# A change to a kernel

A Trainium2 kernel in raw Bass. Each change is traced through the code before it is run; then its result is given, and at the end why.

## The inputs

From the reference program:

~~~python
D_MODEL = 1024
BATCH = 1
SEQ = 512
DEPTH = 2
D_MIX = D_MODEL
RET_HEADS = 8
RET_DK = 64
RET_DV = 64
RET_CHUNK = 128
ROPE_BASE = 10000.0
NSA_HEADS = 8
NSA_KV_HEADS = 2
NSA_GROUP = NSA_HEADS // NSA_KV_HEADS
NSA_DH = 64
CMP_BLOCK = 32
CMP_STRIDE = 16
CMP_HIDDEN = 4 * NSA_DH
SLC_BLOCK = 64
SLC_TOPN = 16
WINDOW = 512
Q_BLOCK = 128
D_FF = 2816
CONV_WIDTH = 3
RMS_EPS = 1e-6
SEL_FORCE = 1e3
NEG_INF = -1e30
IN_SPLITS = (RET_HEADS * RET_DK, RET_HEADS * RET_DK, RET_HEADS * RET_DV, RET_HEADS * RET_DV, NSA_HEADS * NSA_DH, 6 * NSA_KV_HEADS * NSA_DH, 3 * NSA_HEADS)
IN_COLS = 2 * RET_HEADS * RET_DK + 2 * RET_HEADS * RET_DV + NSA_HEADS * NSA_DH + 6 * NSA_KV_HEADS * NSA_DH + 3 * NSA_HEADS
kernel_name = 'hybrid_retnet_nsa_convffn_sandwich'
_drawn_inputs = setup_inputs
def setup_inputs(seed: int = 0) -> dict:
    key = jax.random.key(seed)
    ks = jax.random.split(key, 24)
    nrm = lambda k, shape, s: jax.random.normal(k, shape, jnp.float32) * s
    gain = lambda k: 1.0 + 0.05 * jax.random.normal(k, (DEPTH, D_MODEL), jnp.float32)
    L = CMP_BLOCK * NSA_DH
    return {
        'x': nrm(ks[0], (BATCH, SEQ, D_MODEL), 1.0),
        'ln_mix_pre': gain(ks[1]),
        'ln_mix_post': gain(ks[2]),
        'ln_ffn_pre': gain(ks[3]),
        'ln_ffn_post': gain(ks[4]),
        'w_in': nrm(ks[5], (DEPTH, D_MODEL, IN_COLS), D_MODEL ** -0.5),
        'w_out': nrm(ks[6], (DEPTH, D_MIX, D_MODEL), D_MIX ** -0.5),
        'cmp_k_pos': nrm(ks[7], (DEPTH, CMP_BLOCK, NSA_DH), 0.1),
        'cmp_k_w1': nrm(ks[8], (DEPTH, L, CMP_HIDDEN), L ** -0.5),
        'cmp_k_b1': nrm(ks[9], (DEPTH, CMP_HIDDEN), 0.01),
        'cmp_k_w2': nrm(ks[10], (DEPTH, CMP_HIDDEN, NSA_DH), CMP_HIDDEN ** -0.5),
        'cmp_k_b2': nrm(ks[11], (DEPTH, NSA_DH), 0.01),
        'cmp_v_pos': nrm(ks[12], (DEPTH, CMP_BLOCK, NSA_DH), 0.1),
        'cmp_v_w1': nrm(ks[13], (DEPTH, L, CMP_HIDDEN), L ** -0.5),
        'cmp_v_b1': nrm(ks[14], (DEPTH, CMP_HIDDEN), 0.01),
        'cmp_v_w2': nrm(ks[15], (DEPTH, CMP_HIDDEN, NSA_DH), CMP_HIDDEN ** -0.5),
        'cmp_v_b2': nrm(ks[16], (DEPTH, NSA_DH), 0.01),
        'ffn_w_up': nrm(ks[17], (DEPTH, D_MODEL, 2 * D_FF), D_MODEL ** -0.5),
        'ffn_conv_w': nrm(ks[18], (DEPTH, CONV_WIDTH, 2 * D_FF), CONV_WIDTH ** -0.5),
        'ffn_conv_b': nrm(ks[19], (DEPTH, 2 * D_FF), 0.01),
        'ffn_w_down': nrm(ks[20], (DEPTH, D_FF, D_MODEL), D_FF ** -0.5),
    }
def setup_inputs(seed=0):
    import zlib
    import numpy as np
    out = dict(_drawn_inputs(seed))
    spreads = {}
    factors = {'cmp_k_pos': 6.716,
     'cmp_k_b1': 64.0,
     'cmp_k_b2': 64.0,
     'cmp_v_b1': 8.0,
     'cmp_v_b2': 4.471,
     'ffn_conv_b': 4.197}
    for name, (base, spread) in spreads.items():
        noise = np.random.default_rng([zlib.crc32(name.encode()), seed]).standard_normal(out[name].shape)
        drawn = base * np.exp(spread * noise) if base else spread * noise
        out[name] = jnp.asarray(drawn.astype(out[name].dtype))
    for name, factor in factors.items():
        out[name] = (out[name] * factor).astype(out[name].dtype)
    return out
~~~

## The kernel

This version passes the check below. Parts that the changes do not touch are left out, as marked.

~~~python
from contextlib import ExitStack
import numpy as np
import concourse.bass as bass
from concourse import mybir
F32 = mybir.dt.float32
F32R = mybir.dt.float32r
BF16 = mybir.dt.bfloat16
ACT = mybir.ActivationFunctionType
ALU = mybir.AluOpType
AXX = mybir.AxisListType.X
P = 128
DEPTH, SEQ, D = 2, 512, 1024
T = SEQ // P
KD = D // P
RH, DK = 8, 64
NH, NKV, DH = 8, 2, 64
G = NH // NKV
CB, CS = 32, 16
NC = (SEQ - CB) // CS + 1
NCP = 32
HID = 4 * DH
FF = 2816
KF = FF // P
EPS = 1e-6
# ... lines 25 to 31 stand in the diff
RING = 6
QUAD = 4
C_T = 0
C_TV = C_T + 16
NTV = 2 * NKV * DH + 3 * NH
C_MIX = C_TV + 4
MIXED = [("f", 0), ("f", 1), ("k", 0), ("k", 1), ("k", 2), ("f", 2), ("k", 3), ("f", 3), ("v", 0), ("v", 1), ("f", 4),
         ("v", 2), ("v", 3), ("f", 5), ("f", 6), ("f", 7)]
C_AT = {what: C_MIX + n for n, what in enumerate(MIXED)}
C_WO = C_MIX + len(MIXED)
# ... lines 42 to 50 left out
O_ID = O_DE + 4
O_CA = O_ID + P
O_CM = O_CA + P
O_II = O_CM + T * NCP
# ... lines 55 to 58 left out
Q_B2K = Q_W2 + 4 * DH
Q_CV = Q_B2K + 2
NPAR = Q_CV + 2 * KF * 4
MIDDLE = [("turn", 0), ("first", 0), ("score", 0), ("second", 0), ("zb", 0), ("out", 0),
          ("turn", 1), ("first", 1), ("score", 1), ("norm", 0), ("second", 1), ("zb", 1), ("out", 1), ("k", 0),
# ... lines 64 to 72 stand in the diff
        def sb(name, shape, dt=F32, stack=ctx):
            return stack.enter_context(nc.sbuf_tensor(name, shape, dt))
        sems = {}
        def sem(name, per_layer, start=0):
            s = ctx.enter_context(nc.semaphore(name))
            sems[name] = (s, per_layer, start)
            return s
        def upto(s, layer, count):
            per, start = next((n, f) for q, n, f in sems.values() if q is s)
            assert count + start > 0, s
            return layer * per + (count + start)
# ... lines 84 to 92 left out
            raw = sb("raw", [P, RING, CW], F32, as_loaded)
        w_lo = sb("w_lo", [P, RING, CW], F32R)
# ... lines 95 to 98 left out
        par = sb("par", [P, NPAR])
        b2v = sb("b2v", [NCP, DH])
        gate = sb("gate", [P, T, 3 * NH])
# ... lines 102 to 112 left out
        s_bias = sb("s_bias", [P, SB, G])
        s_sum = sb("s_sum", [P, SB, G])
        s_rec = sb("s_rec", [P, SB, G])
        minus_one = sb("minus_one", [P, 2])
        gate_inv = sb("gate_inv", [P, T, 3 * NH])
        c_stat = sb("c_stat", [P, NH * T])
        c_rec = sb("c_rec", [P, NH * T])
        VS = sb("VS", [P, T, 2 * NKV, 2 * DH], F32R)
        KcH = sb("KcH", [P, NKV * NCP], F32R)
        KcL = sb("KcL", [P, NKV * NCP], F32R)
        VcS = sb("VcS", [NCP, NKV, 2 * DH], F32R)
        kcf = sb("kcf", [DH, NKV * NCP])
        vcf = sb("vcf", [NCP, NKV, DH])
# ... lines 126 to 152 left out
            QS = sb("QS", [P, NH, SEQ], F32R, mixer)
            E = sb("E", [P, EB, G, SEQ], F32, mixer)
            cE = sb("cE", [P, NKV, T * G, NCP], F32, mixer)
# ... lines 156 to 160 left out
        bank = ctx.enter_context(nc.psum_tensor("bank", [P, 8, 512], F32))
# ... lines 162 to 171 left out
        r32 = lambda ap: ap.bitcast(F32)
# ... lines 173 to 176 left out
        w_used = sem("w_used", NCH)
# ... lines 178 to 201 left out
        inv_ready = sem("inv_ready", 1)
# ... lines 203 to 208 left out
        kc_done = sem("kc_done", 1)
        vc_done = sem("vc_done", 1)
        kc_f = sem("kc_f", 1)
        kc_h = sem("kc_h", 2)
        kc_l = sem("kc_l", 2)
        vc_f = sem("vc_f", 1)
        vc_h = sem("vc_h", 1)
        vc_l = sem("vc_l", 1)
        qk_turned = sem("qk_turned", 8)
        qk_copied = sem("qk_copied", 8)
        qx_ready = sem("qx_ready", 4)
        st_done = sem("st_done", 8)
        st_masked = sem("st_masked", 8)
# ... lines 222 to 230 left out
        y_l = sem("y_l", 4)
        k_h = sem("k_h", 8)
        k_l = sem("k_l", 8)
# ... lines 234 to 251 stand in the diff
        pt_done = sem("pt_done", NI)
# ... lines 253 to 255 left out
        oa_done = sem("oa_done", T * NKV)
        of_done = sem("of_done", 2 * T * NKV)
        oh_done = sem("oh_done", T * NKV)
        ol_done = sem("ol_done", T * NKV)
# ... lines 260 to 264 left out
        gh = sem("gh", KF)
# ... lines 266 to 283 stand in the diff
        UNIT_ITEMS = []
        for n, (i, g, b) in enumerate(UNITS):
            at = len(ITEMS)
# ... lines 287 to 291 left out
        FIRST_OF_V = {v: min(k for k, it in enumerate(ITEMS) if it[1] == v) for v in range(T * NKV)}
        LAST_OF_V = {v: max(k for k, it in enumerate(ITEMS) if it[1] == v) for v in range(T * NKV)}
        last_turn = lambda n: max(k for k, it in enumerate(ITEMS) if it[0] == n)
        E_AT, E_AFTER, last_user, slot, room = [], [], {}, -1, 0
        for n, (i, g, b) in enumerate(UNITS):
            width = P * (i + 1)
            if room < width or 2 * width > SEQ:
                slot, room, after = (slot + 1) % EB, SEQ, last_user.get((slot + 1) % EB)
            E_AT.append((slot, SEQ - room))
# ... lines 301 to 311 stand in the diff
        RS_RET = lambda n: 2 * n
# ... lines 313 to 345 left out
        SQ_AT, RS_AT, XS_AT, XC_AT = {}, {}, {}, {}
# ... lines 347 to 427 left out
        def _(pool):
# ... lines 429 to 465 left out
            pool.wait_ge(lo_ready, 4)
# ... lines 467 to 473 stand in the diff
                        pool.wait_ge(head_sum, upto(head_sum, l, n + 1))
                        if n:
                            pool.wait_ge(y_step, upto(y_step, l, 2 * n))
# ... lines 477 to 503 stand in the diff
                    for unit, p in pairs_at(k - 2):
                        scale(unit, p)
# ... lines 506 to 514 left out
        def _(act):
            def hi(layer, c):
                s = slot_of(layer, c)
                act.wait_ge(raw_loaded[s], 16 * ((layer * NCH + c) // RING + 1))
                nc.scalar.activation(w_hi[:, s, :], raw_slot(s), ACT.Copy).then_inc(hi_ready, 1)
            def square(tau, what, t, out, src):
                at = SQ_AT[tau, what, t]
                if at > 1:
                    act.wait_ge(sq_done, at - 1)
# ... lines 524 to 569 left out
            for l in range(DEPTH):
# ... lines 571 to 598 left out
                def out_squares(n):
# ... lines 600 to 602 left out
                    nc.scalar.activation(osq[:], bank[:, 6, :], ACT.Square, scale=2.0 * DK ** -0.5).then_inc(osq_ready, 1)
# ... lines 604 to 609 left out
                def hidden(s):
                    act.wait_ge(hid_turned, upto(hid_turned, l, s + 1))
                    for m in range(2):
                        nc.scalar.activation(hid[:, s, m, :], bank[:, 0, HID + m * 64:HID + (m + 1) * 64],
                                             ACT.Gelu_apprx_tanh,
                                             bias=par[:, Q_B1 + 2 * s + m:Q_B1 + 2 * s + m + 1])\
                            .then_inc(hid_ready, 1)
                def keys_first(f):
                    chunk_used(act, l, C_AT["f", f])
                    for g in range(NKV):
                        for half in range(2):
                            nc.scalar.activation(KH[half * DH:(half + 1) * DH, 2 * (f - 2) + g, :],
                                                 bank[g * DH:(g + 1) * DH, F_BANK[f], :], ACT.Copy).then_inc(k_h, 1)
                def queries_first(f):
# ... lines 624 to 630 stand in the diff
                        turned_copies(n)
# ... lines 632 to 635 left out
                    if what == "hidden":
                        hidden(n)
                    if what == "keep":
                        (keys_first if n < 4 else queries_first)(n)
                    if what in ("k", "v", "second"):
# ... lines 641 to 674 stand in the diff
                    act.wait_ge(pt_done, upto(pt_done, l, k + 1))
# ... lines 676 to 681 left out
                def out_first(v):
# ... lines 683 to 685 left out
                    nc.scalar.activation(o_a[:], bank[0:DH, O_BANK(v), :], ACT.Copy).then_inc(oa_done, 1)
# ... lines 687 to 691 left out
                for k in range(NI + 4):
                    if k + 1 in WO_CHUNK_AT:
                        hi(l, WO_CHUNK_AT[k + 1])
                    if k < NI:
# ... lines 696 to 706 stand in the diff
                    if k - 3 in LAST_OF_V.values():
# ... lines 708 to 713 left out
                def conv_first(it, p, s, first=False):
# ... lines 715 to 720 left out
                    nc.scalar.activation(cv[:, p, s, :], bank[:, u, :], ACT.Identity,
                                         bias=w2[:, col:col + 1, 3], scale=w2[:, col:col + 1, 2])\
# ... lines 723 to 749 left out
        def _(dve):
            def minus(out, a, b):
                return nc.vector.tensor_tensor(out, a, b, ALU.subtract)
# ... lines 753 to 806 left out
            for l in range(DEPTH):
# ... lines 808 to 898 left out
                def z_build(s):
# ... lines 900 to 904 left out
                    for half in range(2):
                        rows = slice(half * DH, (half + 1) * DH)
                        for g in range(NKV):
                            src = bank[g * DH:(g + 1) * DH, s, :].rearrange("p (c m a) -> p m a c", m=8, a=2)
                            for m8 in range(2):
                                pos = par[rows, Q_POS + 16 * s + 8 * m8:Q_POS + 16 * s + 8 * m8 + 8]
                                nc.vector.tensor_tensor(
                                    zf[rows, 8 * m8:8 * m8 + 8, g, 0:NC], src[:, :, half, m8:m8 + NC],
                                    pos.unsqueeze(2).broadcast_to([DH, 8, NC]), ALU.add).then_inc(z_step, 1)
                def z_rest(s):
                    dve.wait_ge(z_step, upto(z_step, l, 1 + 8 * (s + 1)))
                    dve.wait_ge(z_h, upto(z_h, l, s + 1))
                    minus(zs[:, :, 1, :], zf[:].rearrange("p m g c -> p m (g c)"), r32(zs[:, :, 0, :])).then_inc(z_l, 1)
                def keys_rest(f):
                    dve.wait_ge(k_h, upto(k_h, l, 4 * (f - 1)))
                    for g in range(NKV):
                        for half in range(2):
                            rows = slice(half * DH, (half + 1) * DH)
                            minus(KL[rows, 2 * (f - 2) + g, :], bank[g * DH:(g + 1) * DH, F_BANK[f], :],
                                  r32(KH[rows, 2 * (f - 2) + g, :])).then_inc(k_l, 1)
# ... lines 925 to 932 stand in the diff
                        turned(n)
# ... lines 934 to 947 left out
                    if what in ("k", "v") and n == 3:
# ... lines 949 to 951 left out
                            dve.wait_ge(hid_turned, upto(hid_turned, l, 1))
# ... lines 953 to 1013 stand in the diff
                    minus(pt_l[0:rows, k % 2, :], bank[0:rows, PT_BANK(k), :], r32(pt_h[0:rows, k % 2, :]))\
                        .then_inc(ptl, 1)
                def out_sum(v):
# ... lines 1017 to 1020 left out
                    for m in range(2):
                        view = lambda ap: ap.rearrange("p (a b c) -> p a b c", a=2, b=2)[:, :, m, :]
                        nc.vector.tensor_tensor(o_f[m * DH:(m + 1) * DH, :, :],
# ... lines 1024 to 1053 stand in the diff
                        compressed_first(1)
# ... lines 1055 to 1062 stand in the diff
                    if k - 3 in LAST_OF_V.values():
# ... lines 1064 to 1067 left out
                def ff_rest(k):
                    dve.wait_ge(gh, upto(gh, l, k + 1))
                    minus(ff_lo(k), gff[:, k, :], r32(ff_hi(k))).then_inc(gl, 1)
                def conv_step(it, first=False):
                    for p in range(2):
                        for s in range(2):
# ... lines 1074 to 1077 left out
                            nc.vector.scalar_tensor_tensor(
                                out=y[:, 1:SEQ], in0=u[:, 0:SEQ - 1], scalar=taps[:, col:col + 1, 1],
                                in1=y[:, 1:SEQ], op0=ALU.mult, op1=ALU.add).then_inc(cv_step, 1)
                            dve.wait_ge(cv_step, l * (4 * KF) + it * 8 + (4 * p + 2 * s + 1 + AHEAD))
                            nc.vector.scalar_tensor_tensor(
                                out=y[:, 2:SEQ], in0=u[:, 0:SEQ - 2], scalar=taps[:, col:col + 1, 0],
                                in1=y[:, 2:SEQ], op0=ALU.mult, op1=ALU.add).then_inc(cv_step, 1)
# ... lines 1085 to 1098 left out
        def _(pe):
# ... lines 1100 to 1135 left out
            def feature_tile(layer, f, ks):
                c = C_AT["f", f]
                s = slot_of(layer, c)
                arrived(layer, c)
                for k in ks:
                    cols = slice(k * P, (k + 1) * P)
                    for n, (a, v) in enumerate(passes((w_hi[:, s, cols], w_lo[:, s, cols]),
                                                      (act_hi[:, k, :], act_lo[:, k, :]))):
                        last = mm(bank[:, F_BANK[f], :], a, v, start=(k == 0 and n == 0),
                                  stop=(k == KD - 1 and n == 2))
                if k == KD - 1:
                    last.then_inc(w_used, 1)
            pe.wait_ge(masks_loaded, 16)
            pe.wait_ge(const_cast, 3)
            for l in range(DEPTH):
# ... lines 1151 to 1236 left out
                def turn_hidden(s):
                    pe.wait_ge(hraw_ready, upto(hraw_ready, l, s + 1))
                    for m in range(2):
                        last = mm(bank[:, 0, HID + m * 64:HID + (m + 1) * 64], hraw[:, m * P:(m + 1) * P], fold,
                                  start=True, stop=True)
                    last.then_inc(hid_turned, 1)
                for what, n in MIDDLE:
# ... lines 1244 to 1255 left out
                    if what == "first":
                        if n == 2:
# ... lines 1258 to 1266 stand in the diff
                def second_layer():
                    pe.wait_ge(hid_ready, upto(hid_ready, l, 4))
                    w2 = par[:, Q_W2:Q_B2K].rearrange("p (s m d) -> p s m d", s=2, m=2)
                    for m in range(2):
# ... lines 1271 to 1280 stand in the diff
                def job_scores(z):
                    n, first, count = JOBS[z]
# ... lines 1283 to 1291 stand in the diff
                       stop=False, skip_group_check=True)
                    for q in range(count):
                        query = QS[:, G * g + first + q, i * P:(i + 1) * P]
                        dst = bank[:, S_BANK(z), q * width:(q + 1) * width]
                        mm(dst, query, KH[:, 2 * b + g, 0:width], start=False, stop=False, skip_group_check=True)
                        last = mm(dst, query, KL[:, 2 * b + g, 0:width], start=False, stop=True,
                                  skip_group_check=True)
                    last.then_inc(s_done, 1)
                def compressed_scores(g, t):
                    b = CMP_BANK[g]
                    if t == 0:
# ... lines 1303 to 1308 stand in the diff
                    for r in range(G):
                        at = (t * G + r) * NCP
                        q = QS[:, G * g + r, t * P:(t + 1) * P]
                        for m, key in enumerate((KcH, KcL)):
                            last = mm(bank[:, b, at:at + NCP], q, key[:, g * NCP:(g + 1) * NCP],
                                      start=False, stop=(m == 1), skip_group_check=True)
                    if t == T - 1:
                        last.then_inc(cs_done, 1)
# ... lines 1317 to 1323 stand in the diff
                        last = nc.tensor.transpose(bank[:, 0, a * P:(a + 1) * P], qr[:, n, a * P:(a + 1) * P], ident)
                    last.then_inc(y_turned, 1)
                def wo_half_0(t, c):
# ... lines 1327 to 1333 stand in the diff
                        pe.wait_ge(ol_done, upto(ol_done, l, T + T - t))
                    for kk in range(2):
# ... lines 1336 to 1338 left out
                        rows = (act_hi[:, k, t * P:(t + 1) * P], act_lo[:, k, t * P:(t + 1) * P])
                        for n, (a, b) in enumerate(passes(rows, (w_hi[:, s, cols], w_lo[:, s, cols]))):
                            last = mm(bank[:, t, :], a, b, start=(k == 0 and n == 0), stop=(k == KD - 1 and n == 2))
                    if t == (HALF_0_FIRST, HALF_0)[c // 2][-1]:
# ... lines 1343 to 1375 stand in the diff
                def product(k):
                    n, v, j = ITEMS[k]
                    first = k == FIRST_OF_V[v]
                    o = bank[:, O_BANK(v), :]
                    if first:
                        if v >= 2:
                            pe.wait_ge(of_done, upto(of_done, l, 2 * (v - 1)))
                        elif v:
                            pe.wait_ge(c_step, upto(c_step, l, 3))
                        else:
                            pe.wait_ge(y_step, upto(y_step, l, 8))
                    if n is None:
                        pe.wait_ge(vc_l, upto(vc_l, l, 1))
                        g = query_tile(v)[1]
                        w, rows = VcS[:, g, :], NCP
                    else:
                        i, g, b = UNITS[n]
                        w, rows = VS[:, j, 2 * b + g, :], P
                    pe.wait_ge(ptl, upto(ptl, l, k + 1))
                    mm(o, w, pt_h[0:rows, k % 2, :], start=first, stop=False)
                    mm(o, w, pt_l[0:rows, k % 2, :], start=False, stop=(k == LAST_OF_V[v])).then_inc(pv_done, 1)
# ... lines 1397 to 1491 left out
def _constants():
# ... lines 1493 to 1501 left out
    scale = f(DK ** -0.5)
# ... lines 1503 to 1505 left out
    out[:, O_XI:O_ZE] = np.repeat(xi.reshape(4, 2, 1, P), DK, axis=2).reshape(4, P, P).transpose(1, 0, 2).reshape(P, -1)
    out[:, O_ZE:O_BD] = np.exp((P - 1 - i)[:, None] * log_g[None, :])
    out[:DK, O_BD:O_BD + DK] = scale
# ... lines 1509 to 1519 stand in the diff
    st = stream.reshape(DEPTH, NCH, P, CW)
# ... lines 1521 to 1538 left out
    for half in range(2):
# ... lines 1540 to 1584 left out
~~~

## The check

Each version is built for the chip and then run in the instruction-level simulator with its race detector on. The run must end, and the outputs must be finite and agree with the reference within bounds. A version can fail by a data race, a semaphore race, a deadlock, NaN or inf, wrong values, a read of memory that it has not written, or a refusal by the build. The simulator fills memory that was never written with NaN and refuses most reads of bytes that still belong to an earlier tile. The race detector takes semaphore waits and drains, with what follows from them, as order. Queue order serves between TensorE's matmuls and transposes, except in the row-tile case below; on another engine it does not order a compute instruction's write after an earlier compute instruction's read, whatever the distance. It also counts as data races, when nothing orders them, two engines on one PSUM bank and 32-partition quadrant, reads included; two matmuls from different row tiles of one tiling mode into one bank and quadrant; and two Pool instructions in which different Q7 cores both read or both write the same 16 partitions, the cores being counted from each operand's start partition. A wait on an engine's compute instruction covers its earlier compute instructions. Most reads of SBUF or PSUM bytes last written under another tensor's name are refused, padding included.

## Change 1, to the kernel above

~~~diff
--- before.py
+++ after.py
@@ -25,7 +25,8 @@
 NEG = -1e30
 NEG_GUARD = -1e29
 SM = DH ** -0.5
-EB = 3
+EB = 4
+EARLY = 16
 SB = 8
 NTAU = 2 * DEPTH + 1
 CW = 1024
@@ -64,9 +65,9 @@
           ("turn", 2), ("k", 1), ("first", 2), ("score", 2), ("norm", 1), ("k", 2), ("second", 2), ("out", 2),
           ("k", 3), ("keep", 2), ("turn", 3), ("first", 3), ("hidden", 0), ("score", 3), ("norm", 2), ("second", 3),
           ("out", 3), ("keep", 3), ("v", 0), ("first", 4), ("norm", 3), ("v", 1), ("second", 4), ("keep", 4),
-          ("v", 2), ("v", 3), ("first", 5), ("hidden", 1), ("second", 5), ("keep", 5)]
+          ("v", 2), ("v", 3)]
 RET_NORM_AFTER = {C_MIX + 4: 0, C_MIX + 6: 1, C_MIX + 9: 2, C_MIX + 11: 3}
-F_BANK = (0, 1, 1, 7, 2, 3, 0, 0)
+F_BANK = (0, 1, 1, 7, 4, 5, 0, 0)
 def build(nc, x_in, wstream, gains, pars, b2v_in, consts, x_out):
     ctx = ExitStack()
     with ctx:
@@ -234,18 +235,25 @@
         q_h = sem("q_h", 8)
         q_l = sem("q_l", 8)
         cs_done = sem("cs_done", 2)
-        c_step = sem("c_step", 16)
+        c_step = sem("c_step", 14)
         c_exp = sem("c_exp", 2)
         NU = T * NKV * 2
-        JOBS = []
-        for n in range(NU):
+        JOBS = [(n, r, 1) for p in range(2) for n in range(4) for r in (2 * p, 2 * p + 1)]
+        for n in range(4, NU):
             per_bank = SEQ // (P * (T - n // 2 % T))
             JOBS += [(n, r, per_bank) for r in range(0, G, per_bank)]
-        heads_through = [G * n + r + count for n, r, count in JOBS]
+        EXP_NO = {}
+        for n, r, count in JOBS:
+            for q in range(count):
+                EXP_NO[n, r + q] = len(EXP_NO) + 1
+        heads_through = [EXP_NO[n, r + count - 1] for n, r, count in JOBS]
+        PAIRS = [(0, 0), (1, 0), (2, 0), (3, 0), (0, 1), (1, 1), (2, 1), (3, 1)]
+        PAIRS += [(n, p) for n in range(4, NU) for p in range(2)]
+        PAIR_NO = {pair: at for at, pair in enumerate(PAIRS)}
+        scaled_through = lambda n, r: 2 * PAIR_NO[n, r // 2] + r % 2 + 1
         s_done = sem("s_done", len(JOBS))
-        m_step = sem("m_step", 2 * len(JOBS))
+        m_step = sem("m_step", len(JOBS))
         e_done = sem("e_done", G * NU)
-        r_step = sem("r_step", 2 * NU)
         rec_done = sem("rec_done", 2 * NU)
         p_scaled = sem("p_scaled", G * NU)
         NI = T * NKV + 2 * NKV * T * (T + 1) // 2
@@ -266,18 +274,19 @@
         gl = sem("gl", KF)
         dn_done = sem("dn_done", 2 * T - 2)
         stored = sem("stored", 0)
-        S_BANK = lambda z: 1 + z % 3
+        S_BANK = lambda z: 1 + z % 3 if z < 38 else 1 + z % 2 if z < 42 else 1
+        LAST_IN_BANK = lambda z: max(y for y in range(z) if S_BANK(y) == S_BANK(z))
         PT_BANK = lambda k: 4 + k % 2
         O_BANK = lambda v: 6 + v % 2
         HALF_0_FIRST, HALF_0 = (0, 3, 1, 2), (3, 2, 1, 0)
-        CMP_BANK, CMP_AT = (7, 0), (0, 15)
-        Q7_AT = 0
-        Y_AT = (18, 20, 22, 24)
-        WO_AT = {26: [(0, 0)], 28: [(0, 1)], 36: [(3, 0)], 37: [(3, 1)], 38: [(1, 0)], 39: [(1, 1)], 40: [(2, 0)],
-                 41: [(2, 1)], 43: [(3, 2)], 44: [(3, 3)], 46: [(2, 2)], 47: [(2, 3)]}
+        CMP_BANK, CMP_AT = (7, 0), (0, 22)
+        Q7_AT = 1
+        Y_AT = (10, 12, 14, 16)
+        WO_AT = {24: [(0, 0)], 26: [(0, 1)], 28: [(3, 0)], 31: [(3, 1)], 36: [(2, 0)], 37: [(2, 1)], 38: [(3, 2)],
+                 39: [(3, 3)], 40: [(1, 0)], 41: [(1, 1)], 44: [(2, 2)], 45: [(2, 3)]}
         ff_hi = lambda k: g_hi[:, k, :] if k < 2 else act_hi[:, (k - 2) % KD, :]
         ff_lo = lambda k: g_lo[:, k, :] if k < 2 else act_lo[:, (k - 2) % KD, :]
-        WO_CHUNK_AT = {7: C_WO + 2, 16: C_WO + 3, 31: C_WO + 4, 39: C_WO + 5}
+        WO_CHUNK_AT = {1: C_WO + 1, 8: C_WO + 2, 17: C_WO + 3, 27: C_WO + 4, 33: C_WO + 5}
         UNITS = [(i, g, b) for g in range(NKV) for i in reversed(range(T)) for b in range(2)]
         query_tile = lambda v: (T - 1 - v % T, v // T)
         ITEMS = []
@@ -301,11 +310,14 @@
             E_AFTER.append(after)
             room -= width
             last_user[slot] = n
-        EARLY = 8
-        SCORES_AT = dict(zip(range(EARLY, len(JOBS)), [k for k in range(37) if k != 18]))
-        for z, at in SCORES_AT.items():
-            n = JOBS[z][0]
-            assert at >= (last_turn(E_AFTER[n]) if E_AFTER[n] is not None else 0) and at + 4 <= UNIT_ITEMS[n][0], z
+        UNIT_SCORES = {4: (3, 4), 5: (5, 6), 6: (7,), 7: (9,), 8: (11, 12, 13, 14), 9: (15, 16, 17, 18),
+                       10: (19, 20, 21, 22), 11: (23, 24, 25, 26), 12: (28, 30), 13: (32, 34), 14: (36,), 15: (38,)}
+        SCORES_AT = {}
+        for n, places in UNIT_SCORES.items():
+            for at in places:
+                SCORES_AT[EARLY + len(SCORES_AT)] = at
+                assert at >= last_turn(E_AFTER[n]) and at + 4 <= UNIT_ITEMS[n][0], n
+        assert len(SCORES_AT) + EARLY == len(JOBS)
         jobs_at = lambda k: [z for z, at in SCORES_AT.items() if at == k]
         pairs_at = lambda k: [(JOBS[z][0], p) for z in jobs_at(k) for p in range(2)
                               if JOBS[z][1] < 2 * p + 2 <= JOBS[z][1] + JOBS[z][2]]
@@ -467,7 +479,7 @@
             for l in range(DEPTH):
                 for c in range(4, C_MIX):
                     split_lo(l, c)
-                for c in range(C_MIX, C_WO + 2):
+                for c in range(C_MIX, C_WO + 1):
                     split_lo(l, c)
                     if c in RET_NORM_AFTER:
                         n = RET_NORM_AFTER[c]
@@ -477,27 +489,28 @@
                             pool.wait_ge(hr_step, upto(hr_step, l, RS_RET(n)))
                         inv_root_heads(l, n)
                 def scale(n, p):
-                    i = UNITS[n][0]
+                    i, g, b = UNITS[n]
                     slot, col = E_AT[n]
                     heads = slice(2 * p, 2 * p + 2)
                     if n >= SB:
-                        pool.wait_ge(p_scaled, upto(p_scaled, l, G * (n - SB) + 2 * p + 2))
-                    pool.wait_ge(r_step, upto(r_step, l, 2 * n + p + 1))
+                        pool.wait_ge(p_scaled, upto(p_scaled, l, scaled_through(n - SB, 2 * p + 1)))
+                    pool.wait_ge(e_done, upto(e_done, l, EXP_NO[n, 2 * p + 1]))
                     nc.gpsimd.tensor_tensor(s_rec[:, n % SB, heads], s_sum[:, n % SB, heads], minus_one[:],
                                             ALU.pow).then_inc(rec_done, 1)
-                    pool.wait_ge(rec_done, upto(rec_done, l, 2 * n + p + 1))
+                    pool.wait_ge(rec_done, upto(rec_done, l, PAIR_NO[n, p] + 1))
                     for r in (2 * p, 2 * p + 1):
                         e = E[:, slot, r, col:col + P * (i + 1)]
-                        nc.gpsimd.tensor_tensor(e, e, s_rec[:, n % SB, r:r + 1].broadcast_to([P, P * (i + 1)]),
-                                                ALU.mult).then_inc(p_scaled, 1)
+                        weight = 3 * (G * g + r) + b + 1
+                        nc.gpsimd.tensor_scalar(e, e, s_rec[:, n % SB, r:r + 1], gate[:, i, weight:weight + 1],
+                                                ALU.mult, ALU.mult).then_inc(p_scaled, 1)
                 def out_rest(v):
                     i, g = query_tile(v)
                     dst = (slice(None), slice(4 + 2 * g, 6 + 2 * g), slice(i * P, (i + 1) * P))
                     pool.wait_ge(oh_done, upto(oh_done, l, v + 1))
                     nc.gpsimd.tensor_tensor(act_lo[dst], o_f[:], r32(act_hi[dst]), ALU.subtract).then_inc(ol_done, 1)
-                for n in range(2):
-                    for p in range(2):
-                        scale(n, p)
+                pool.wait_ge(inv_ready, upto(inv_ready, l, 1))
+                for n, p in PAIRS[:EARLY // 2]:
+                    scale(n, p)
                 for k in range(NI + 4):
                     if k in WO_CHUNK_AT:
                         split_lo(l, WO_CHUNK_AT[k])
@@ -624,7 +637,8 @@
                     chunk_used(act, l, C_AT["f", f])
                     for m in range(2):
                         nc.scalar.activation(QS[m * DH:(m + 1) * DH, 2 * (f - 4) + m, :],
-                                             bank[m * DH:(m + 1) * DH, F_BANK[f], :], ACT.Copy).then_inc(q_h, 1)
+                                             bank[m * DH:(m + 1) * DH, F_BANK[f], :], ACT.Copy, scale=-SM)\
+                            .then_inc(q_h, 1)
                 act.wait_ge(par_loaded, upto(par_loaded, l, 32))
                 for what, n in MIDDLE:
                     if what == "turn":
@@ -641,34 +655,44 @@
                         hi(l, C_AT["f" if what == "second" else what, n] + 4)
                     if what == "k" and n == 3:
                         z_round(1)
-                act.wait_ge(kc_done, upto(kc_done, l, 1))
-                nc.scalar.activation(kcf[:], bank[0:DH, 0, 0:NKV * NCP], ACT.Identity,
-                                     bias=par[0:DH, Q_B2K:Q_B2K + 1]).then_inc(kc_f, 1)
-                act.wait_ge(kc_f, upto(kc_f, l, 1))
-                for half in range(2):
-                    nc.scalar.activation(KcH[half * DH:(half + 1) * DH, :], kcf[:], ACT.Copy).then_inc(kc_h, 1)
-                act.wait_ge(vc_f, upto(vc_f, l, 1))
-                nc.scalar.activation(VcS[:, :, 0:DH], vcf[:], ACT.Copy).then_inc(vc_h, 1)
+                def compressed_keys():
+                    act.wait_ge(kc_done, upto(kc_done, l, 1))
+                    nc.scalar.activation(kcf[:], bank[0:DH, 0, 0:NKV * NCP], ACT.Identity,
+                                         bias=par[0:DH, Q_B2K:Q_B2K + 1]).then_inc(kc_f, 1)
+                    act.wait_ge(kc_f, upto(kc_f, l, 1))
+                    for half in range(2):
+                        nc.scalar.activation(KcH[half * DH:(half + 1) * DH, :], kcf[:], ACT.Copy).then_inc(kc_h, 1)
+                def compressed_values():
+                    act.wait_ge(vc_f, upto(vc_f, l, 1))
+                    nc.scalar.activation(VcS[:, :, 0:DH], vcf[:], ACT.Copy).then_inc(vc_h, 1)
                 def exps(z):
                     n, first, count = JOBS[z]
                     slot, col = E_AT[n]
                     width = P * (UNITS[n][0] + 1)
-                    act.wait_ge(m_step, upto(m_step, l, 2 * z + 2))
+                    act.wait_ge(m_step, upto(m_step, l, z + 1))
                     if E_AFTER[n] is not None:
                         act.wait_ge(pt_done, upto(pt_done, l, last_turn(E_AFTER[n]) + 1))
                     if n >= SB:
-                        act.wait_ge(rec_done, upto(rec_done, l, 2 * (n - SB) + (first + count + 1) // 2))
+                        act.wait_ge(rec_done, upto(rec_done, l, PAIR_NO[n - SB, (first + count - 1) // 2] + 1))
                     for q in range(count):
                         r = first + q
                         nc.scalar.activation(E[:, slot, r, col:col + width], bank[:, S_BANK(z), q * width:(q + 1) * width],
-                                             ACT.Exp, bias=s_bias[:, n % SB, r:r + 1], scale=SM,
+                                             ACT.Exp, bias=s_bias[:, n % SB, r:r + 1], scale=-1.0,
                                              accum_out=s_sum[:, n % SB, r:r + 1]).then_inc(e_done, 1)
                 def y_round(n):
                     act.wait_ge(y_turned, upto(y_turned, l, n + 1))
                     nc.scalar.activation(act_hi[:, 0:4, n * P:(n + 1) * P],
                                          bank[:, 0, :].rearrange("p (k c) -> p k c", k=4), ACT.Copy).then_inc(y_h, 1)
                 for z in range(EARLY):
+                    if z == 1:
+                        hidden(1)
+                    if z == 6:
+                        queries_first(5)
                     exps(z)
+                    if z == 4:
+                        compressed_keys()
+                    if z == 8:
+                        compressed_values()
                 queries_first(6)
                 def p_round(k):
                     rows = NCP if ITEMS[k][0] is None else P
@@ -696,11 +720,11 @@
                         p_round(k)
                     for g in range(NKV):
                         if k == CMP_AT[g] + 1:
-                            act.wait_ge(c_step, upto(c_step, l, 8 * g + 3))
-                            nc.scalar.activation(cE[:, g], cE[:, g], ACT.Exp, scale=SM).then_inc(c_exp, 1)
+                            act.wait_ge(c_step, upto(c_step, l, 7 * g + 3))
+                            nc.scalar.activation(cE[:, g], cE[:, g], ACT.Exp, scale=-1.0).then_inc(c_exp, 1)
                     for z in jobs_at(k - 1):
                         exps(z)
-                    if k == Q7_AT + 9:
+                    if k == Q7_AT + 8:
                         queries_first(7)
                     if k in Y_AT:
                         y_round(Y_AT.index(k))
@@ -925,8 +949,11 @@
                 def queries_rest(f):
                     dve.wait_ge(q_h, upto(q_h, l, 2 * (f - 3)))
                     for m in range(2):
-                        minus(QS[(1 - m) * DH:(2 - m) * DH, 2 * (f - 4) + m, :], bank[m * DH:(m + 1) * DH, F_BANK[f], :],
-                              r32(QS[m * DH:(m + 1) * DH, 2 * (f - 4) + m, :])).then_inc(q_l, 1)
+                        nc.vector.scalar_tensor_tensor(
+                            out=QS[(1 - m) * DH:(2 - m) * DH, 2 * (f - 4) + m, :],
+                            in0=bank[m * DH:(m + 1) * DH, F_BANK[f], :], scalar=-SM,
+                            in1=r32(QS[m * DH:(m + 1) * DH, 2 * (f - 4) + m, :]), op0=ALU.mult, op1=ALU.subtract)\
+                            .then_inc(q_l, 1)
                 dve.wait_ge(par_loaded, upto(par_loaded, l, 32))
                 for what, n in MIDDLE:
                     if what == "turn":
@@ -953,61 +980,54 @@
                         nc.vector.tensor_copy(hraw[:], bank[:, 0, 0:HID]).then_inc(hraw_ready, 1)
                         if which == 0:
                             z_rest(1)
-                dve.wait_ge(vc_done, upto(vc_done, l, 1))
-                nc.vector.tensor_tensor(vcf[:], bank[0:NCP, 5, 0:NKV * DH]
-                                        .rearrange("p (g d) -> p g d", g=NKV),
-                                        b2v[:].unsqueeze(1).broadcast_to([NCP, NKV, DH]), ALU.add)\
-                    .then_inc(vc_f, 1)
-                dve.wait_ge(kc_h, upto(kc_h, l, 2))
-                for half in range(2):
-                    minus(KcL[half * DH:(half + 1) * DH, :], kcf[:], r32(KcH[0:DH, :])).then_inc(kc_l, 1)
-                dve.wait_ge(vc_h, upto(vc_h, l, 1))
-                minus(VcS[:, :, DH:2 * DH], vcf[:], r32(VcS[:, :, 0:DH])).then_inc(vc_l, 1)
-                def maxima(z):
+                def compressed_rests():
+                    dve.wait_ge(vc_done, upto(vc_done, l, 1))
+                    nc.vector.tensor_tensor(vcf[:], bank[0:NCP, 4, 0:NKV * DH]
+                                            .rearrange("p (g d) -> p g d", g=NKV),
+                                            b2v[:].unsqueeze(1).broadcast_to([NCP, NKV, DH]), ALU.add)\
+                        .then_inc(vc_f, 1)
+                    dve.wait_ge(kc_h, upto(kc_h, l, 2))
+                    for half in range(2):
+                        minus(KcL[half * DH:(half + 1) * DH, :], kcf[:], r32(KcH[0:DH, :])).then_inc(kc_l, 1)
+                def compressed_values_rest():
+                    dve.wait_ge(vc_h, upto(vc_h, l, 1))
+                    minus(VcS[:, :, DH:2 * DH], vcf[:], r32(VcS[:, :, 0:DH])).then_inc(vc_l, 1)
+                def minima(z):
                     n, first, count = JOBS[z]
                     width = P * (UNITS[n][0] + 1)
-                    bias = s_bias[:, n % SB, first:first + count]
                     dve.wait_ge(s_done, upto(s_done, l, z + 1))
                     if n >= SB:
-                        dve.wait_ge(e_done, upto(e_done, l, heads_through[z] - G * SB))
-                    nc.vector.reduce_max(bias, bank[:, S_BANK(z), 0:count * width].rearrange("p (q c) -> p q c", q=count),
-                                         AXX).then_inc(m_step, 1)
-                    dve.wait_ge(m_step, upto(m_step, l, 2 * z + 1))
-                    nc.vector.tensor_scalar(bias, bias, NEG_GUARD, -SM, ALU.max, ALU.mult).then_inc(m_step, 1)
+                        dve.wait_ge(e_done, upto(e_done, l, EXP_NO[n - SB, first + count - 1]))
+                    nc.vector.tensor_reduce(out=s_bias[:, n % SB, first:first + count],
+                                            in_=bank[:, S_BANK(z), 0:count * width]
+                                            .rearrange("p (q c) -> p q c", q=count), axis=AXX, op=ALU.min)\
+                        .then_inc(m_step, 1)
                 dve.wait_ge(inv_ready, upto(inv_ready, l, 1))
-                def factors(n, p):
-                    i, g, b = UNITS[n]
-                    sums = s_sum[:, n % SB, 2 * p:2 * p + 2]
-                    dve.wait_ge(e_done, upto(e_done, l, G * n + 2 * p + 2))
-                    gs = gate_inv[:, i, :].rearrange("p (h b) -> p h b", b=3)[:, G * g + 2 * p:G * g + 2 * p + 2, b + 1]
-                    nc.vector.scalar_tensor_tensor(out=sums, in0=sums, scalar=1e-30, in1=gs, op0=ALU.max,
-                                                   op1=ALU.mult).then_inc(r_step, 1)
                 def y_rest(n):
                     dve.wait_ge(y_h, upto(y_h, l, n + 1))
                     minus(act_lo[:, 0:4, n * P:(n + 1) * P], bank[:, 0, :].rearrange("p (k c) -> p k c", k=4),
                           r32(act_hi[:, 0:4, n * P:(n + 1) * P])).then_inc(y_l, 1)
                 def compressed_first(g):
-                    at, b = 8 * g, CMP_BANK[g]
+                    at, b = 7 * g, CMP_BANK[g]
                     rows = bank[:, b, :].rearrange("p (r c) -> p r c", c=NCP)
+                    stat = c_stat[:, g * 16:g * 16 + 16]
                     dve.wait_ge(cs_done, upto(cs_done, l, g + 1))
-                    nc.vector.reduce_max(c_stat[:, g * 16:g * 16 + 16], rows, AXX).then_inc(c_step, 1)
+                    nc.vector.tensor_reduce(out=stat, in_=rows, axis=AXX, op=ALU.min).then_inc(c_step, 1)
                     dve.wait_ge(c_step, upto(c_step, l, at + 1))
-                    nc.vector.tensor_scalar(c_stat[:, g * 16:g * 16 + 16], c_stat[:, g * 16:g * 16 + 16], NEG_GUARD, None,
-                                            ALU.max).then_inc(c_step, 1)
+                    nc.vector.tensor_scalar(stat, stat, -NEG_GUARD, None, ALU.min).then_inc(c_step, 1)
                     dve.wait_ge(c_step, upto(c_step, l, at + 2))
-                    nc.vector.tensor_tensor(cE[:, g], rows, c_stat[:, g * 16:g * 16 + 16].unsqueeze(2)
-                                            .broadcast_to([P, 16, NCP]), ALU.subtract).then_inc(c_step, 1)
+                    nc.vector.tensor_tensor(cE[:, g], rows, stat.unsqueeze(2).broadcast_to([P, 16, NCP]),
+                                            ALU.subtract).then_inc(c_step, 1)
                 for z in range(EARLY):
-                    maxima(z)
-                    if z == 3:
-                        compressed_first(0)
-                        factors(0, 0)
-                    if z == 5:
-                        factors(0, 1)
-                    if z == 7:
-                        factors(1, 0)
+                    minima(z)
+                    if z == 4:
+                        compressed_rests()
+                    if z == 6:
+                        queries_rest(5)
+                    if z == 8:
+                        compressed_values_rest()
+                compressed_first(0)
                 queries_rest(6)
-                factors(1, 1)
                 def p_rest(k):
                     rows = NCP if ITEMS[k][0] is None else P
                     dve.wait_ge(pth, upto(pth, l, k + 1))
@@ -1024,30 +1044,26 @@
                                                 view(bank[DH:P, O_BANK(v), :]), view(o_a[:]), ALU.add)\
                             .then_inc(of_done, 1)
                 def compressed_step(g, n):
-                    at = 8 * g
+                    at = 7 * g
                     rec = c_rec[:, g * 16:g * 16 + 16]
                     if n == 2:
                         dve.wait_ge(c_exp, upto(c_exp, l, g + 1))
                         nc.vector.reduce_sum(rec, cE[:, g], AXX).then_inc(c_step, 1)
                     if n == 3:
                         dve.wait_ge(c_step, upto(c_step, l, at + 4))
-                        nc.vector.tensor_scalar(rec, rec, 1e-30, None, ALU.max).then_inc(c_step, 1)
+                        nc.vector.scalar_tensor_tensor(
+                            out=rec.rearrange("p (t r) -> p t r", t=T), in0=rec.rearrange("p (t r) -> p t r", t=T),
+                            scalar=1e-30,
+                            in1=gate_inv[:].rearrange("p t (g r b) -> p g t r b", g=NKV, b=3)[:, g, :, :, 0],
+                            op0=ALU.max, op1=ALU.mult).then_inc(c_step, 1)
                     if n == 4:
                         dve.wait_ge(c_step, upto(c_step, l, at + 5))
                         nc.vector.reciprocal(rec, rec).then_inc(c_step, 1)
                     if n == 5:
                         dve.wait_ge(c_step, upto(c_step, l, at + 6))
-                        nc.vector.tensor_tensor(rec.rearrange("p (t r) -> p t r", t=T),
-                                                rec.rearrange("p (t r) -> p t r", t=T),
-                                                gate[:].rearrange("p t (g r b) -> p g t r b", g=NKV, b=3)[:, g, :, :, 0],
-                                                ALU.mult).then_inc(c_step, 1)
-                    if n == 6:
-                        dve.wait_ge(c_step, upto(c_step, l, at + 7))
                         nc.vector.tensor_tensor(cE[:, g], cE[:, g], rec.unsqueeze(2).broadcast_to([P, T * G, NCP]),
                                                 ALU.mult).then_inc(c_step, 1)
                 for k in range(NI + 3):
-                    for unit, p in pairs_at(k - 2):
-                        factors(unit, p)
                     if k < NI:
                         p_rest(k)
                     if k == CMP_AT[1]:
@@ -1055,8 +1071,8 @@
                     for g in range(NKV):
                         compressed_step(g, k - CMP_AT[g])
                     for z in jobs_at(k):
-                        maxima(z)
-                    if k == Q7_AT + 9:
+                        minima(z)
+                    if k == Q7_AT + 8:
                         queries_rest(7)
                     if k - 1 in Y_AT:
                         y_rest(Y_AT.index(k - 1))
@@ -1258,9 +1274,8 @@
                             pe.wait_ge(z_step, upto(z_step, l, 17))
                         if n == 3:
                             pe.wait_ge(state_step, upto(state_step, l, 5))
-                        if n in (4, 5):
-                            pe.wait_ge(qk_copied, upto(qk_copied, l, 8))
-                            pe.wait_ge(qx_ready, upto(qx_ready, l, 4))
+                        if n == 4:
+                            pe.wait_ge(st_masked, upto(st_masked, l, 8))
                         feature_tile(l, n, range(0, 4))
                     if what == "second":
                         feature_tile(l, n, range(4, KD))
@@ -1271,10 +1286,10 @@
                         last = mm(bank[0:DH, 0, 0:NKV * NCP], w2[:, 0, m, :], hid[:, 0, m, :],
                                   start=(m == 0), stop=(m == 1))
                     last.then_inc(kc_done, 1)
-                    pe.wait_ge(st_masked, upto(st_masked, l, 8))
+                    pe.wait_ge(q_l, upto(q_l, l, 2))
                     for g in range(NKV):
                         for m in range(2):
-                            last = mm(bank[0:NCP, 5, g * DH:(g + 1) * DH],
+                            last = mm(bank[0:NCP, 4, g * DH:(g + 1) * DH],
                                       hid[:, 1, m, g * NCP:(g + 1) * NCP], w2[:, 1, m, :],
                                       start=(m == 0), stop=(m == 1))
                     last.then_inc(vc_done, 1)
@@ -1283,9 +1298,11 @@
                     i, g, b = UNITS[n]
                     width = P * (i + 1)
                     if z >= 3:
-                        pe.wait_ge(e_done, upto(e_done, l, heads_through[z - 3]))
+                        pe.wait_ge(e_done, upto(e_done, l, heads_through[LAST_IN_BANK(z)]))
                     else:
                         pe.wait_ge(k_l, upto(k_l, l, 8))
+                        pe.wait_ge(qk_copied, upto(qk_copied, l, 8))
+                        pe.wait_ge(qx_ready, upto(qx_ready, l, 4))
                     pe.wait_ge(q_l, upto(q_l, l, 2 * ((G * g + first + count - 1) // 2 + 1)))
                     diagonal = bank[:, S_BANK(z), 0:count * width].rearrange("p (q c) -> p q c", q=count)[:, :, P * i:width]
                     mm(diagonal, ident_b[:], causal_b[:].unsqueeze(1).broadcast_to([P, count, P]), start=True,
@@ -1303,6 +1320,8 @@
                         pe.wait_ge(kc_l, upto(kc_l, l, 2))
                         pe.wait_ge(k_l, upto(k_l, l, 8))
                         pe.wait_ge(q_l, upto(q_l, l, 4 * (g + 1)))
+                        if g:
+                            pe.wait_ge(y_l, upto(y_l, l, 4))
                         mask = cmask_b[:].rearrange("p (t c) -> p t c", t=T)
                         mm(bank[:, b, :], ident_b[:], mask.unsqueeze(2).broadcast_to([P, T, G, NCP]),
                            start=True, stop=False, skip_group_check=True)
@@ -1317,7 +1336,7 @@
                 def turn_y(n):
                     if n == 0:
                         pe.wait_ge(y_step, upto(y_step, l, 8))
-                        pe.wait_ge(c_step, upto(c_step, l, 8 + 3))
+                        pe.wait_ge(q_l, upto(q_l, l, 8))
                     else:
                         pe.wait_ge(y_l, upto(y_l, l, n))
                     for a in range(4):
@@ -1327,7 +1346,9 @@
                     arrived(l, C_WO + c)
                     if c == 0:
                         pe.wait_ge(y_l, upto(y_l, l, 4))
-                        if t:
+                        if t == 0:
+                            pe.wait_ge(c_step, upto(c_step, l, 7 + 3))
+                        else:
                             z = max(z for z in range(len(JOBS)) if S_BANK(z) == t)
                             pe.wait_ge(e_done, upto(e_done, l, heads_through[z]))
                     if c == 2:
@@ -1343,33 +1364,37 @@
                         last.then_inc(w_used, 1)
                     elif c == 3:
                         last.then_inc(wo_done, 1)
-                second_layer()
-                for z in range(EARLY):
-                    job_scores(z)
-                    if z in (2, 3):
-                        compressed_scores(0, 2 * z - 4)
-                        compressed_scores(0, 2 * z - 3)
-                    if z == 1:
+                EARLY_AFTER = {1: (0,), 2: (1,), 3: (2,), 4: (3,), 5: (4,), 6: (5,), 7: (6,), 8: (7,), 10: (8,), 11: (9, 10),
+                               12: (11,), 13: (12,), 14: (13,), 15: (14, 15)}
+                for n in range(2 * KD):
+                    if n == KD:
                         pe.wait_ge(kc_f, upto(kc_f, l, 1))
-                    if z >= 1:
-                        feature_tile(l, 6, range(z - 1, z if z < 7 else KD))
+                    feature_tile(l, 5 + n // KD, range(n % KD, n % KD + 1))
+                    for z in EARLY_AFTER.get(n, ()):
+                        job_scores(z)
+                    if n == 2:
+                        turn_hidden(1)
+                    if n == 5:
+                        second_layer()
+                    if n >= 12:
+                        compressed_scores(0, n - 12)
                 def turn_p(k):
                     n, v, j = ITEMS[k]
                     if k >= 2:
                         pe.wait_ge(ptl, upto(ptl, l, k - 1))
                     else:
-                        pe.wait_ge(st_masked, upto(st_masked, l, 8))
+                        pe.wait_ge(q_l, upto(q_l, l, 4))
                         pe.wait_ge(vc_f, upto(vc_f, l, 1))
                     if n is None:
                         i, g = query_tile(v)
-                        pe.wait_ge(c_step, upto(c_step, l, 8 * g + 8))
+                        pe.wait_ge(c_step, upto(c_step, l, 7 * g + 7))
                         for r in range(G):
                             last = nc.tensor.transpose(bank[0:NCP, PT_BANK(k), r * P:(r + 1) * P],
                                                        cE[:, g, i * G + r, :], ident)
                     else:
                         for r in range(G):
                             if j == 0:
-                                pe.wait_ge(p_scaled, upto(p_scaled, l, G * n + r + 1))
+                                pe.wait_ge(p_scaled, upto(p_scaled, l, scaled_through(n, r)))
                             last = nc.tensor.transpose(bank[:, PT_BANK(k), r * P:(r + 1) * P],
                                                        E[:, E_AT[n][0], r, E_AT[n][1] + j * P:E_AT[n][1] + (j + 1) * P], ident)
                     last.then_inc(pt_done, 1)
@@ -1509,11 +1534,11 @@
     out[DK:, O_BD + DK:O_DE] = scale
     out[:, O_DE:O_ID] = np.repeat(np.exp(P * log_g).astype(f).reshape(4, 2), DK, axis=1).T
     out[:, O_ID:O_CA] = np.eye(P, dtype=f)
-    out[:, O_CA:O_CM] = np.where(np.arange(P)[None, :] <= np.arange(P)[:, None], 0, NEG)
+    out[:, O_CA:O_CM] = np.where(np.arange(P)[None, :] <= np.arange(P)[:, None], 0, -NEG)
     tok = np.arange(SEQ).reshape(T, P).T[:, :, None]
     c = np.arange(NCP)[None, None, :]
     out[:, O_II:] = np.tile(np.eye(P // 2, dtype=f), (2, 1))
-    out[:, O_CM:O_II] = np.where((c < NC) & (c * CS + CB - 1 <= tok), 0, NEG).reshape(P, -1)
+    out[:, O_CM:O_II] = np.where((c < NC) & (c * CS + CB - 1 <= tok), 0, -NEG).reshape(P, -1)
     return out
 def _stream(w_in, w_out, kw1, vw1, w_up, w_down):
     stream = np.zeros((DEPTH * NCH, P, CW), np.float32)
~~~

### Trace

1. The hunks in order.
 - Constants: `EB` 3→4, `EARLY = 16`.
 - `MIDDLE` loses feature tile 5 and hidden 1. `F_BANK[4], [5]` move to banks 4, 5.
 - `JOBS` is reordered; `EXP_NO`, `PAIRS` are new. `m_step` is halved, `r_step` removed, `c_step` becomes 14.
 - `S_BANK`, `CMP_AT`, `Q7_AT`, `Y_AT`, `WO_AT`, `WO_CHUNK_AT` and `SCORES_AT` are remade.
 - Pool: waits `inv_ready`; `scale` multiplies by `s_rec` and `gate`.
 - ACT: queries are scaled by `-SM`; compressed copies move among the early jobs.
 - DVE: max becomes min, `factors` goes, compressed steps shrink to 7.
 - PE: early jobs interleave with tiles 5 and 6; vc moves to bank 4; waits move.
 - Masks change sign.

2. Job counts. Units 0..3 give 16 single-head jobs. Units 4,5 give 2 each, 6,7 one each, 8..11 four each, 12,13 two each, 14,15 one each: 28 more, 44 in all. `UNIT_SCORES` lists 2+2+1+1+16+2+2+1+1 = 28 places, so the count assert holds. Slots: units 0..3 take 0,1,2,3; 4 and 5 share 0 after unit 0; 6 and 7 share 1; 8 takes 2, 9 takes 3, 10 takes 0 after 5. The lines filling `ITEMS` are left out. With the compressed item last in each v, unit 4 needs at ≥ 3 and is at 3, unit 10 needs 19 and is at 19, unit 15 needs 38+4 ≤ 46. The asserts hold on that layout.

3. Signs. Scores are −SM·q·k with +1e30 masks. `minima` gives −max, and `scale=-1.0` with that bias gives exp(SM·s − max). For an all-masked compressed row the minimum is clamped to 1e29, 1e30−1e29 is about 9e29, its exp is 0, and the sum is floored at 1e-30. That stays finite. The queries' rest is `bank*(-SM) - QS_hi`, the right remainder, with one PSUM and one SBUF input.

4. Counters. Does the pair order match? Early Pool trips run `PAIRS[:8]`; `EXP_NO[0,1]`=2, `EXP_NO[3,1]`=8, `EXP_NO[0,3]`=10, in ACT's order. `scaled_through(0,2)` = 2·4+1 = 9, the ninth multiply. For unit 8, ACT waits `PAIR_NO[0,0]+1` = 1 before rewriting `s_sum`. `c_step` per group is 3 then 4,5,6,7, and `turn_p` waits `7 * g + 7`. These agree.

5. Banks 4 and 5. Tile 4 waits `st_masked` 8; tile 5 follows on PE. vc in bank 4 follows `pe.wait_ge(q_l, upto(q_l, l, 2))`, and `queries_rest(4)` itself waited for ACT. `turn_p` at k<2 waits `q_l` 4 and `vc_f`. Banks 2 and 3 are released to jobs by `qk_copied` and `qx_ready`, now under z<3. Closed by those waits.

6. A cycle among the early jobs? PE n=2 turns hidden 1 after job 1; ACT runs `hidden(1)` after `exps(0)`. `second_layer` at n=5 follows job 4, and `compressed_keys` follows `exps(4)`. Tile 5 ends at n=7, and `queries_first(5)` precedes `exps(6)`. Job 8 at n=10 needs `q_l` 4, which DVE gives after `minima(6)`. No cycle appears.

7. Late banks. z=35 is bank 3's last, at 24, and (3,0) at 28 waits its `e_done`. z=41 is bank 2's last, at 34, before (2,0) at 36. z=43 is bank 1's last, at 38, before (1,0) at 40. This explains why `WO_AT` now places row tile 2 before 1. Bank 0 at 24 waits `c_step` 10. PSUM is ordered.

8. Does that reorder fit the release of the weight slots? `HALF_0_FIRST, HALF_0 = (0, 3, 1, 2), (3, 2, 1, 0)` is unchanged, and `wo_half_0` releases by `if t == (HALF_0_FIRST, HALF_0)[c // 2][-1]: ... last.then_inc(w_used, 1)`. For c=0 and 1 the releasing tile is t=2. Before, the order was 0 (26, 28), 3 (36, 37), 1 (38, 39), 2 (40, 41), so t=2 was last. Now it is 0 (24, 26), 3 (28, 31), 2 (36, 37), 1 (40, 41).
 `w_used` therefore rises for chunk `C_WO` at k=36 and `C_WO+1` at k=37, while (1,0) at 40 and (1,1) at 41 still read those slots of `w_hi` and `w_lo`.

9. Is the early release harmless? With `RING = 6`, chunk `C_WO+6` takes `C_WO`'s slot. ACT's rewrite of `w_hi` and Pool's of `w_lo` might come after the item loop, where `pv_done` of item 47 would cover PE's reads at 40 and 41. The raw load differs. `raw = sb("raw", [P, RING, CW], F32, as_loaded)` stands one indent deeper, on its own stack, and the next line `w_lo = sb("w_lo", [P, RING, CW], F32R)` is back outside with the same shape. The indent suggests `raw`'s stack has closed, so `w_lo` takes its bytes. The DMA's lines are left out, but a reload of that slot is what `w_used` guards. So `w_used` lets the load of `C_WO+6` start after k=36, and it may write the bytes that (1,0) reads as `w_lo` at k=40. A semaphore that fired at (2,0) covers only PE instructions up to (2,0). The wait in (1,0), `arrived(l, C_WO)`, looks backwards and does not hold the DMA. Nothing printed orders the pair.

10. Remaining places. `WO_CHUNK_AT` has `C_WO+1` at 1, with `hi` at ACT k=0, replacing the one lost with ("second", 5). The Pool `tensor_scalar` has two fp32 [P,1] scalars. `gate` is now read by Pool after `inv_ready`; its producer is left out. `E` grows by 8 KiB and the total cannot be formed.

11. Weighing. Arithmetic, counters and PSUM order hold. The stale `HALF_0_FIRST` frees two weight slots before their last reads in each layer. The expected first failure is a race between a weight-load DMA write and TensorE's read of `w_lo`; a refused read under the name `raw` is a weaker alternative. It would be harmless if `raw` and `w_lo` did not share bytes.

Verdict before the run: it fails with a data race (chance of passing: 14 in 100).

### Result

The version failed with a data race.

~~~text
RaceCondition: Single-core race (core 0)
READ(w_lo) without proper synchronization with prior op WRITE(raw) that updates raw_loaded0 to 128, but this READ only waited on raw_loaded0 >= 112. The prior op is SDMA packets on HWDGE queue of SP (qSPDynamicHW) engines 0,1,2,3,4,5,6,7,8,9,10,11,12,13,14,15 (#52 on engine 0).
Prior Instruction I-142 :  SP DMACopy wait:S[w_used]>=37 out=[dt.float32@raw_set:[[6144, 128], [1, 1024]]] in=[dt.float32@wstream_set+5505024:[[1024, 128], [1, 1024]]] queue=qSPDynamicHW mode=Copy oob_is_err=True cce_op=AluOpType.bypass single_packet=False ant_dge_precooked=True  update:S[raw_loaded0]+=16
Current Instruction I-7531 :  PE Matmult out=[dt.float32@bank_set+512:[[4096, 128], [1, 512]]] in=[dt.float32r@w_lo_set:[[6144, 128], [1, 512]], dt.float32r@act_hi_set+128:[[4096, 128], [1, 128]]] start_tensor_calc=False stop_tensor_calc=False tile_size=(128, 128) tile_position=(0, 0) 
~~~

## Trying a fix

Steps 8 and 9 found this: the DMA's offset gives chunk 42, `C_WO+6`, let in by `w_used` >= 37; the matmul into `bank_set+512` is t=1, reading chunk 36 in `w_lo`. `HALF_0_FIRST` must end with 1, since bank 1 is free last; `HALF_0` still fits.

~~~diff
--- before.py
+++ after.py
@@ -279,5 +279,5 @@
         PT_BANK = lambda k: 4 + k % 2
         O_BANK = lambda v: 6 + v % 2
-        HALF_0_FIRST, HALF_0 = (0, 3, 1, 2), (3, 2, 1, 0)
+        HALF_0_FIRST, HALF_0 = (0, 3, 2, 1), (3, 2, 1, 0)
         CMP_BANK, CMP_AT = (7, 0), (0, 22)
         Q7_AT = 1
~~~

Chunks `C_WO` and `C_WO+1` are now released by (1,0) at 40 and (1,1) at 41, their last readers, still once each and in order. The chunks fetched within the item loop reach only `C_WO+5` and need older slots, so the later release should not block them. The risk left is a fault after item 40 that the race hid, in the left-out tail or in the second layer. A pass is likely. Chance of passing: 87 in 100.

The patched version passed the check.

The patched version passed, so the release of `C_WO` and `C_WO+1` now follows their last readers; it was not run on a chip. The patch cures the fault, keeps the new `WO_AT`, and gives up only the earlier start of the loads into those two slots. The forecast's "reach only `C_WO+5`" is true of the splits in `WO_CHUNK_AT`; the load of `C_WO+6` may start after 40. That `HALF_0` fits rests on left-out lines.

## Why change 1 failed

The deciding rule comes from the code's own ring protocol: `w_used` may rise for a chunk no earlier than with the last matmul that reads the chunk in its slot. Before the change t=2 did run last, at 40 and 41, so the tuple (0, 3, 1, 2) was right and protected these reads. A chip would be exposed too: the Trainium skill's architecture page calls unsynchronised access to the same memory a real hazard. Whether a chip would read wrong weights there has not been run.

The trace in hindsight. The forecast before the first run was right. Steps 8 and 9 decided it, and both hold.

Step 9 inferred from an indent that `raw` and `w_lo` share bytes, with the DMA's lines left out; the message settles the first with WRITE(raw) against READ(w_lo), and the guard by `w_used` with I-142's wait.

Step 2 assumed an `ITEMS` layout from left-out lines; the check reached the run, so the asserts held. Step 11's refused read under the name `raw` did not come first. Its finding that arithmetic, counters and PSUM order hold is borne out by the pass of the patched version.

To carry over. When a change reorders the uses of a ring slot in a schedule table, check that the release semaphore is still raised no earlier than by the last use in the new order, including through any separate tuple that names the releasing use.
